# A change to a kernel

A Trainium2 kernel in raw Bass. Each change is traced through the code before it is run; then its result is given, and at the end why.

## The inputs

From the reference program:

~~~python
D_MODEL = 1024
BATCH = 1
SEQ = 256
DEPTH = 2
MEM_LEN = 256
EPS = 1e-6
BLOCK_Q = 128
CONV_W = 3
CONV_CH = D_MODEL // 2
DIFF_HEADS = 4
DIFF_HEAD_DIM = 64
DIFF_V_DIM = 2 * DIFF_HEAD_DIM
DIFF_QK = DIFF_HEADS * 2 * DIFF_HEAD_DIM
DIFF_WIDTH = DIFF_HEADS * DIFF_V_DIM
EVEN_IN = 3 * CONV_CH + 2 * DIFF_QK + DIFF_WIDTH
EVEN_OUT = CONV_CH + DIFF_WIDTH
SB_HEADS = 16
SB_HEAD_DIM = D_MODEL // SB_HEADS
X_HEADS = 4
X_HEAD_DIM = D_MODEL // X_HEADS
D_FF = 2816
N_EVEN = (DEPTH + 1) // 2
N_ODD = DEPTH // 2
N_A_LAYERS = DEPTH // 2
N_B_LAYERS = DEPTH - N_A_LAYERS
A_HEADS = 8
A_HEAD_DIM = 128
A_WIDTH = A_HEADS * A_HEAD_DIM
A_CONV = 4
A_CHUNK = 64
B_HEADS = 16
B_GROUPS = 2
B_HPG = B_HEADS // B_GROUPS
B_HEAD_DIM = 64
B_WIDTH = B_HEADS * B_HEAD_DIM
N_BRANCH = 3
L_CMP = 32
CMP_STRIDE = 16
CMP_HIDDEN = 256
L_SLC = 64
N_SEL = 16
WINDOW = 512
Q_BLOCK = 64
NUM_BUCKETS = 32
MAX_DISTANCE = 128
NEG_INF = -1e30
SEL_BOOST = 1e9
_drawn_inputs = setup_inputs
def setup_inputs(seed=0):
    out = dict(first_inputs(seed))
    for name, value in second_inputs(seed + 1).items():
        if name != "x":
            out[name + "_2"] = value
    return out
def setup_inputs(seed=0):
    import zlib
    import numpy as np
    out = dict(_drawn_inputs(seed))
    spreads = {}
    factors = {'norm_xattn': 8.0,
     'norm_mem': 8.0,
     'norm_ffn': 3.218,
     'even_q_gain': 6.369,
     'even_k_gain': 5.59,
     'even_subln': 5.102,
     'x_q_gain': 8.0,
     'x_k_gain': 8.0,
     'rel_bias_2': 8.0,
     'ada_b_2': 5.843,
     'norm_g_2': 8.0,
     'a_onorm_g_2': 8.0,
     'kv_norm_g_2': 8.0,
     'cmp_pos_k_2': 8.0,
     'cmp_pos_v_2': 8.0,
     'cmp_k_w1_2': 8.0,
     'cmp_k_w2_2': 8.0,
     'cmp_v_w1_2': 3.303,
     'cmp_v_w2_2': 2.799,
     'final_g_2': 2.96}
    for name, (base, spread) in spreads.items():
        noise = np.random.default_rng([zlib.crc32(name.encode()), seed]).standard_normal(out[name].shape)
        drawn = base * np.exp(spread * noise) if base else spread * noise
        out[name] = __import__('jax').numpy.asarray(drawn.astype(out[name].dtype))
    for name, factor in factors.items():
        out[name] = (out[name] * factor).astype(out[name].dtype)
    return out
~~~

## The kernel

This version passes the check below. Parts that the changes do not touch are left out, as marked.

~~~python
import math
from contextlib import ExitStack
import numpy as np
import concourse.bass as bass
from concourse import mybir
F32 = mybir.dt.float32
F32R = mybir.dt.float32r
I32 = mybir.dt.int32
ACT = mybir.ActivationFunctionType
ALU = mybir.AluOpType
AX = mybir.AxisListType.X
P = 128
# ... lines 13 to 15 left out
KC = D // P
# ... lines 17 to 21 left out
DIFF_HEADS, X_HEADS, SB_HEADS, A_HEADS, B_HEADS = 4, 4, 16, 8, 16
# ... lines 23 to 51 left out
    seg("even_t", tiles("even_w_in", 0, 0, 20))
# ... lines 53 to 75 left out
PCOLS, _at = {}, 0
for _name, _n in [("x", 0), ("norm_mix", 16), ("norm_xattn", 16), ("norm_mem", 16), ("norm_ffn", 16),
                  ("even_conv", 12), ("even_q_gain", 1), ("even_k_gain", 1), ("even_subln", 1),
                  ("x_q_gain", 4), ("x_k_gain", 4), ("ffn_conv", 2 * 3 * 2 * FC), ("lam", 4), ("c", 8),
# ... lines 80 to 82 left out
    PCOLS[_name] = _at
    _at += _n
NPAR = _at
N_FIRST, N_CONST = 9, 35
BUCKET_COLS = 512 + 528
def build(nc, xT, memT, ws, par, onehot, toeplitz, ada_dram, outT, last=None):
    ctx = ExitStack()
    with ctx:
        def sb(name, shape, dt=F32):
            return ctx.enter_context(nc.sbuf_tensor(name, shape, dt))
        def sem(name):
            return ctx.enter_context(nc.semaphore(name))
        X = sb("X", [P, KC, T])
        par_sb = sb("par_sb", [P, NPAR])
# ... lines 97 to 101 left out
        raw = sb("raw", [P, 4, 1024])
        WH = sb("WH", [P, 4, 1024], F32R)
        WL = sb("WL", [P, 4, 1024], F32R)
        PR = sb("PR", [P, 32, T])
        V = sb("V", [P, QT, D])
        OT = sb("OT", [P, KC, T])
        E = sb("E", [P, 4, 512])
        PT = sb("PT", [P, 2, 512])
        G = sb("G", [P, 7, 4, T])
# ... lines 111 to 121 left out
        small = sb("small", [P, 192])
        COL = sb("COL", [P, 2, P])
        OH = sb("OH", [NUM_BUCKETS, BUCKET_COLS])
        eps_col, eps_sub, eps_128 = (small[:, 36 + i:37 + i] for i in range(3))
        memS = G[:, 0:2, :, :].rearrange("p a b t -> p (a b) t")
        banks = [ctx.enter_context(nc.psum_tensor(f"bank{i}", [P, 512], F32)) for i in range(4)]
        down = ctx.enter_context(nc.psum_tensor("down", [P, 4, 512], F32))
        hi = [down[:, i, :] for i in range(4)]
        def pcol(name, i=0, lo=0, hi_=P):
            at = PCOLS[name] + i
            return par_sb[lo:hi_, at:at + 1] if isinstance(at, int) else par_sb[lo:hi_, bass.ds(at, 1)]
        def row(buf, m):
            return buf[:, m, :] if isinstance(m, int) else buf[:, bass.ds(m, 1), :].rearrange("p a t -> p (a t)")
        kinds = {}
        class Sig:
            def __init__(self, name, count):
                if name not in kinds:
                    kinds[name] = [sem(name), 0]
                self.sem, self.base = kinds[name]
                kinds[name][1] += count
        def after(eng, sig, n):
            eng.wait_ge(sig.sem, sig.base + n)
        def inc(ins, sig):
            ins.then_inc(sig.sem, 1)
        raw_landed = [sem(f"raw_landed{r}") for r in range(4)]
        high_ready = sem("high_ready")
        low_ready = sem("low_ready")
        slot_done = sem("slot_done")
        evac_done = sem("evac_done")
        params_in, x_in, mem_in = sem("params_in"), sem("x_in"), sem("mem_in")
        out_stored, buckets_in = sem("out_stored"), sem("buckets_in")
        total = TOTAL if last is None else SEGS[last][0] + SEGS[last][1]
        class Seg:
            def __init__(self, name, e0):
                self.s0, self.n = SEGS[name]
                self.e0 = e0
        S, evacs = {}, 0
        for name in SEGS:
# ... lines 160 to 164 left out
        def split_high(act, s, j):
            if isinstance(s, int) and s + 3 >= total:
                return
            r = (j + 3) % 4
            act.wait_ge(raw_landed[r], landed(s + 3, r))
            nc.scalar.copy(WH[:, r, :], raw[:, r, :]).then_inc(high_ready, 1)
        def split_low(dve, s, j):
            if isinstance(s, int) and s + 3 >= total:
                return
            r = (j + 3) % 4
            dve.wait_ge(high_ready, s + 4)
            nc.vector.tensor_tensor(WL[:, r, :], raw[:, r, :], WH[:, r, :].bitcast(F32),
                                    ALU.subtract).then_inc(low_ready, 1)
# ... lines 178 to 188 left out
        def lin_pe(pe, seg, ready, hook=None):
            if seg.e0:
                pe.wait_ge(evac_done, seg.e0)
            def body(s, j, i):
                pe.wait_ge(low_ready, s + 1)
                if not isinstance(i, int) or i >= 4:
                    pe.wait_ge(evac_done, seg.e0 + i - 3)
                w_hi = WH[:, j, :].rearrange("p (k m) -> p k m", k=KC)
                w_lo = WL[:, j, :].rearrange("p (k m) -> p k m", k=KC)
                out = banks[j][:, 0:T]
                for k in range(KC):
                    if isinstance(i, int) and i == 0:
# ... lines 201 to 205 left out
                mm.then_inc(slot_done, 1)
# ... lines 207 to 209 left out
        def lin_act(act, seg, evac=None, late=None, lag=2, hook=None):
            def body(s, j, i):
                if not isinstance(s, int) or s > 0:
                    act.wait_ge(slot_done, s)
                if late and (not isinstance(i, int) or i >= lag):
                    act.wait_ge(evac_done, seg.e0 + i - lag + 1)
                split_high(act, s, j)
                if evac and (not isinstance(i, int) or i > 0):
                    evac(i - 1, (j + 3) % 4)
                if late and (not isinstance(i, int) or i >= lag):
# ... lines 220 to 222 left out
            slots_of(act, seg, body)
            if evac:
                act.wait_ge(slot_done, seg.s0 + seg.n)
                evac(seg.n - 1, (seg.s0 + seg.n - 1) % 4)
            if late:
# ... lines 228 to 236 stand in the diff
                if hook:
                    hook(i)
            slots_of(dve, seg, body)
            if evac:
                dve.wait_ge(slot_done, seg.s0 + seg.n)
                evac(seg.n - 1, (seg.s0 + seg.n - 1) % 4)
        def evac_copy(dst, m0, scale=1.0, func=ACT.Copy):
            def evac(i, j):
                nc.scalar.activation(row(dst, m0 + i), banks[j][:, 0:T], func, scale=scale).then_inc(evac_done, 1)
            return evac
        def evac_residual(gate=None):
            def evac(i, j):
                if gate is None:
                    ins = nc.vector.tensor_tensor(row(X, i), banks[j][:, 0:T], row(X, i), ALU.add)
                else:
                    ins = nc.vector.scalar_tensor_tensor(row(X, i), banks[j][:, 0:T], gate(i), row(X, i),
                                                         ALU.mult, ALU.add)
                ins.then_inc(evac_done, 1)
            return evac
        def linn_pe(pe, seg, ready, hook=None):
            ready(pe, KC - 1)
            pe.wait_ge(evac_done, seg.e0)
            for i in range(seg.n):
                s, j, kk, g = seg.s0 + i, (seg.s0 + i) % 4, i % 4, i // 4
                pe.wait_ge(low_ready, s + 1)
                for t in range(QT):
                    for k2 in range(2):
                        k = 2 * kk + k2
                        w_hi = WH[:, j, k2 * 512:k2 * 512 + 512]
                        w_lo = WL[:, j, k2 * 512:k2 * 512 + 512]
# ... lines 267 to 271 left out
                mm.then_inc(slot_done, 1)
                if hook:
                    hook(i)
        def linn_act(act, seg, dst, hook=None):
            def take(g):
                for t in range(QT):
                    for c in range(2):
                        nc.scalar.copy(dst[:, t, 512 * g + T * c:512 * g + T * c + T],
                                       banks[2 * (g % 2) + t][:, T * c:T * c + T]).then_inc(evac_done, 1)
            for i in range(seg.n):
                act.wait_ge(slot_done, seg.s0 + i)
# ... lines 283 to 287 left out
            act.wait_ge(slot_done, seg.s0 + seg.n)
            take(seg.n // 4 - 1)
        class Norm:
            def __init__(self, shift=False, per=2, root=True):
# ... lines 292 to 295 left out
                self.h, self.l = (Sig(name, KC // self.split_per) for name in ("norm_high", "norm_low"))
        def log_exp():
            nc.scalar.preload_act_table_set("natural_log_exp_and_others")
        def norm_square(n, src, c):
            k = slice(n.per * c, n.per * c + n.per)
            inc(nc.scalar.activation(SQ[:, k, :], src[:, k, :], ACT.Square), n.sq)
        def norm_mean(pe, n, c):
            after(pe, n.sq, c + 1)
            for k in range(n.per * c, n.per * c + n.per):
                mm = pe.matmul(hi[0][:, 0:T], mean_d[:, :], SQ[:, k, :], start=(k == 0), stop=(k == KC - 1),
                               skip_group_check=True)
            if k == KC - 1:
                inc(mm, n.ss)
# ... lines 309 to 313 left out
        def norm_scale(n, src, gain, k):
            inc(nc.vector.scalar_tensor_tensor(TT[:, k, :], src[:, k, :], gain(k), NR[:, :], ALU.mult, ALU.mult), n.t)
        def norm_high(act, n, shift=None):
            for c in range(KC // n.split_per):
# ... lines 318 to 320 left out
                else:
                    inc(nc.scalar.copy(hH[:, 2 * c:2 * c + 2, :], TT[:, 2 * c:2 * c + 2, :]), n.h)
        def norm_low(dve, n, c, shift=None):
            after(dve, n.h, c + 1)
            if n.shift:
                inc(nc.vector.scalar_tensor_tensor(hL[:, c, :], TT[:, c, :], shift(c), hH[:, c, :].bitcast(F32),
                                                   ALU.add, ALU.subtract), n.l)
            else:
                inc(nc.vector.tensor_tensor(hL[:, 2 * c:2 * c + 2, :], TT[:, 2 * c:2 * c + 2, :],
                                            hH[:, 2 * c:2 * c + 2, :].bitcast(F32), ALU.subtract), n.l)
        def norm_dve(dve, n, src, gain, shift=None, dst=True):
            after(dve, n.root, 1)
            m = 2 // n.split_per
            for c in range(KC // 2 + 1):
                if c < KC // 2:
                    for k in (2 * c, 2 * c + 1):
                        norm_scale(n, src, gain, k)
                if c and dst:
                    for i in range(m * (c - 1), m * c):
                        norm_low(dve, n, i, shift)
# ... lines 341 to 363 stand in the diff
            norm_mean(pe, n, KC - 2)
            norm_mean(pe, n, KC - 1)
        class Split:
            def __init__(self):
                self.h, self.l = Sig("split_high", 4), Sig("split_low", 4)
        def split_pair_high(n, c):
            inc(nc.scalar.copy(hH[:, 2 * c:2 * c + 2, :], OT[:, 2 * c:2 * c + 2, :]), n.h)
        def split_pair_low(dve, n, c):
            after(dve, n.h, c + 1)
            inc(nc.vector.tensor_tensor(hL[:, 2 * c:2 * c + 2, :], OT[:, 2 * c:2 * c + 2, :],
                                        hH[:, 2 * c:2 * c + 2, :].bitcast(F32), ALU.subtract), n.l)
# ... lines 375 to 407 left out
        def heads_act(act, n, ready, first=0):
            log_exp()
            for step in range(first, len(n.items) + 2):
                if step < len(n.items):
                    ready(act, step)
                    heads_square(act, n, step)
                if step - 2 >= first:
                    heads_rsqrt(act, n, step - 2)
# ... lines 416 to 428 left out
        def heads_pe(pe, n, first=0):
            for i in range(first, len(n.items)):
# ... lines 431 to 433 left out
        def heads_scale(dve, n, i):
            src, gain, _, _ = n.items[i]
            r = heads_root(n, i)
            after(dve, n.root, i + 1)
            for c in range(2):
                rc = r[:, 0:T] if n.pair else r[:, T * c:T * c + T]
                if gain is None:
                    inc(nc.vector.tensor_tensor(src[:, c, :], src[:, c, :], rc, ALU.mult), n.done)
                else:
                    inc(nc.vector.scalar_tensor_tensor(src[:, c, :], src[:, c, :], gain(c), rc,
                                                       ALU.mult, ALU.mult), n.done)
        def heads_dve(dve, n, first=0):
            for i in range(first, len(n.items)):
# ... lines 447 to 458 left out
            return hook
        def behind_dve(dve, n, square_at):
            return lambda i: [heads_scale(dve, n, m) for m, at in square_at if i == at + 3]
        def heads_ready(n):
# ... lines 463 to 469 stand in the diff
                self.take, self.negbias, self.factor, self.sums = take, negbias, factor, sums
                self.scored = Sig("attn_scored", n)
                self.biased = Sig("attn_biased", 2 * n if negbias else 0)
                self.least = Sig("attn_least", 2 * n)
# ... lines 474 to 480 left out
        def attn_pe(pe, a, ready):
            ready(pe)
            w = a.shape["width"]
            for step in range(a.n + LP):
                if step < a.n:
                    if step >= 2:
                        after(pe, a.biased if a.negbias else a.exped, 2 * (step - 1))
                    inc(a.scores(pe, step, hi[step % 2]), a.scored)
                u = step - LT
# ... lines 490 to 497 left out
                u = step - LP
# ... lines 499 to 504 left out
        def attn_dve(dve, a):
            for step in range(a.n + 1):
                u = step
                if u < a.n:
# ... lines 509 to 511 left out
                    src = hi[u % 2]
                    if a.negbias:
                        for (r0, r1), nb in zip(a.shape["rows"], a.negbias(u)):
                            inc(nc.vector.tensor_tensor(E[:, u % 4, r0:r1], src[:, r0:r1], nb, ALU.add), a.biased)
                        src = E[:, u % 4, :]
                    for q, (r0, r1) in enumerate(a.shape["rows"]):
                        if a.negbias:
                            after(dve, a.biased, 2 * u + q + 1)
                        inc(nc.vector.tensor_reduce(small[:, 2 * (u % 4) + q:2 * (u % 4) + q + 1],
                                                    src[:, r0:r1], AX, ALU.min), a.least)
                u = step - 1
                if u >= 0 and not a.sums:
                    after(dve, a.exped, 2 * u + 2)
                    r = small[:, 16 + 2 * (u % 4):18 + 2 * (u % 4)]
                    inc(nc.vector.reciprocal(r, small[:, 8 + 2 * (u % 4):10 + 2 * (u % 4)]), a.rcp)
# ... lines 527 to 533 left out
        def attn_act(act, a, then=None):
            w = a.shape["width"]
            for step in range(a.n + LP + 1):
                u = step
                if u < a.n:
                    src = E[:, u % 4, :] if a.negbias else hi[u % 2]
# ... lines 540 to 563 left out
        ada_taken, ada_stored, ada_loaded = sem("ada_taken"), sem("ada_stored"), sem("ada_loaded")
# ... lines 565 to 586 left out
        def ffn_pe(pe, f, ready):
            pe.wait_ge(evac_done, f.e0)
            after(pe, ada, 3)
            def ada_slot(s, j, kk):
                pe.wait_ge(low_ready, s + 1)
# ... lines 592 to 596 left out
                mm.then_inc(slot_done, 1)
# ... lines 598 to 605 left out
            def up(s, j, half, bank):
                pe.wait_ge(low_ready, s + 1)
# ... lines 608 to 617 left out
                mm.then_inc(slot_done, 1)
            def down_of(s, j, c, cu, last=False):
                pe.wait_ge(low_ready, s + 1)
                after(pe, f.lo, c + 1)
                for m in range(KC):
                    out = down[:, m // 2, T * (m % 2):T * (m % 2) + T]
                    w = slice(P * m, P * m + P)
                    pe.matmul(out, WH[:, j, w], aH[:, cu % 2, :], start=False, stop=False, skip_group_check=True)
                    pe.matmul(out, WH[:, j, w], aL[:, cu % 2, :], start=False, stop=False, skip_group_check=True)
                    mm = pe.matmul(out, WL[:, j, w], aH[:, cu % 2, :], start=False, stop=last, skip_group_check=True)
                mm.then_inc(slot_done, 1)
# ... lines 629 to 644 left out
        def ffn_act(act, f):
# ... lines 646 to 653 left out
            def high(c, cu):
                after(act, f.act, c + 1)
                inc(nc.scalar.copy(aH[:, cu % 2, :], upA[:, cu % 2, :]), f.h)
            def step(s, p):
                act.wait_ge(slot_done, s)
                split_high(act, s, p)
            def take(g):
                if not isinstance(g, int) or g > 0:
                    act.wait_ge(ada_stored, g * 16)
                nc.scalar.copy(ada_row, banks[2][0:2, :]).then_inc(ada_taken, 1)
            s = f.seg.s0
            step(s, s % 4)
            step(s + 1, (s + 1) % 4)
            norm_root(act, n_ffn[f.l])
            norm_high(act, n_ffn[f.l])
            step(s + 2, (s + 2) % 4)
            step(s + 3, (s + 3) % 4)
            act.wait_ge(slot_done, s + 4)
            take(6 * f.l)
            for k in range(2 * LAG):
                s = f.s1 + k
                step(s, s % 4)
# ... lines 676 to 678 left out
            def body(s, p, c, u, g):
                step(s, p)
                scaled(c + 1, u + 1)
                act.wait_ge(slot_done, s + 1)
                if u == 3:
                    take(g)
                split_high(act, s + 1, (p + 1) % 4)
                gate(c + 1, u + 1)
                step(s + 2, (p + 2) % 4)
                high(c + 1, u + 1)
# ... lines 689 to 698 stand in the diff
            def conv(c, cu):
                after(dve, f.scaled, 2 * c + 2)
                for half in range(2):
                    y = upY[:, 2 * (cu % 2) + half, :]
                    u = banks[cu % 2][:, T * half:T * half + T]
# ... lines 704 to 716 left out
            def low(c, cu):
                after(dve, f.h, c + 1)
                inc(nc.vector.tensor_tensor(aL[:, cu % 2, :], upA[:, cu % 2, :], aH[:, cu % 2, :].bitcast(F32),
                                            ALU.subtract), f.lo)
            s, l = f.seg.s0, f.l
            split_low(dve, s, s % 4)
            split_low(dve, s + 1, (s + 1) % 4)
            norm_dve(dve, n_ffn[l], X, lambda k: pcol("norm_ffn", 8 * l + k))
            split_low(dve, s + 2, (s + 2) % 4)
            split_low(dve, s + 3, (s + 3) % 4)
            for k in range(2 * LAG):
                s = f.s1 + k
                split_low(dve, s, s % 4)
# ... lines 730 to 732 left out
            def body(s, p, c, u, g):
                split_low(dve, s, p)
                conv(c + 1, u + 1)
                split_low(dve, s + 1, (p + 1) % 4)
                gated(c + 1, u + 1)
                split_low(dve, s + 2, (p + 2) % 4)
                low(c + 1, u + 1)
# ... lines 740 to 749 stand in the diff
                inc(nc.vector.tensor_tensor(X[:, 2 * i:2 * i + 2, :].rearrange("p a t -> p (a t)"), hi[i][:, :],
                                            X[:, 2 * i:2 * i + 2, :].rearrange("p a t -> p (a t)"), ALU.add), f.out)
        def ffn_ready(f):
            return lambda eng: after(eng, f.out, 4)
        SW = 384
# ... lines 755 to 761 left out
        class Stick:
            def __init__(self):
# ... lines 764 to 767 left out
                self.sp, self.masked, self.sums = Sig("stick_softplus", n), Sig("stick_masked", n), Sig("stick_sums", n)
                self.arg, self.w, self.pv, self.out = (Sig("stick_arg", n), Sig("stick_weights", n),
                                                       Sig("stick_pv", n), Sig("stick_out", n))
        def stick_pe(pe, n, ready):
            ready(pe)
            for step in range(n.n + 2):
                c = step
# ... lines 775 to 785 left out
                c = step - 1
                if 0 <= c < n.n:
                    after(pe, n.masked, c + 1)
                    for h in range(2):
                        z, sp = hi[2 * (c % 2) + h], stick[1][:, c % 2, h, :]
                        pe.matmul(z[:, 0:T], neg_tri, sp[:, 0:T], start=False, stop=False, skip_group_check=True)
                        pe.matmul(z[:, P:T], neg_ones, sp[:, T:SW], start=False, stop=False, skip_group_check=True)
                        mm = pe.matmul(z[:, T:SW], neg_tri, sp[:, T:SW], start=False, stop=True,
                                       skip_group_check=True)
                    inc(mm, n.sums)
                c = step - 2
# ... lines 797 to 809 left out
        def stick_dve(dve, n):
            for c in range(n.n):
                z = down[:, 2 * (c % 2):2 * (c % 2) + 2, 0:SW]
                a, sp, w = (x[:, c % 2] for x in stick)
# ... lines 814 to 816 left out
                inc(nc.vector.scalar_tensor_tensor(sp, z, 0.0, a, ALU.max, ALU.add), n.sp)
                after(dve, n.sp, c + 1)
                inc(nc.vector.tensor_tensor(sp, sp, both(strict01), ALU.mult), n.masked)
# ... lines 820 to 851 left out
        def silu_of_c_act(act):
            act.wait_ge(params_in, 16)
# ... lines 854 to 937 left out
        def conv4_scale(i, j):
            inc(nc.scalar.activation(row(PR, i), banks[j][:, 0:T], ACT.Copy, scale=pcol("a_conv", 4 * i + 3)),
# ... lines 940 to 942 left out
        def conv4_dve(dve, seg):
            def tap(i, j, d):
                y = PR[:, i, d:T] if isinstance(i, int) else PR[:, bass.ds(i, 1), d:T].rearrange("p a t -> p (a t)")
                ins = nc.vector.scalar_tensor_tensor(y, banks[j][:, 0:T - d], pcol("a_conv", 4 * i + 3 - d), y,
                                                     ALU.mult, ALU.add)
                ins.then_inc(evac_done, 1) if d == 3 else inc(ins, gcv_tap)
            def body(s, j, i, split=True):
                static = isinstance(i, int)
# ... lines 951 to 956 left out
                if split:
                    split_low(dve, s, j)
# ... lines 959 to 969 left out
        H8 = A_HEADS
        dcol = Sig("delta_columns", 3)
        dbc, dgram, ddiff, dexp = (Sig("delta_spread", H8), Sig("delta_gram", H8), Sig("delta_diff", 2 * H8),
                                   Sig("delta_decay", 2 * H8))
        dmask, dmat, dturn, dtok = (Sig("delta_masked", H8), Sig("delta_matrices", 4 * H8), Sig("delta_turned", H8),
                                    Sig("delta_token", 4 * H8))
        def delta_pe(pe):
# ... lines 977 to 980 left out
            for h in range(H8):
                sp_, gm = hi[h % 2], banks[h % 2]
                kT, qT, vT = PR[:, 8 + h, :], PR[:, h, :], PR[:, 16 + h, :]
                if h >= 2:
                    after(pe, dmat, 4 * (h - 1))
                for at, r in ((0, 32 + h), (T, h)):
                    mm = pe.matmul(sp_[:, at:at + T], ident[0:64, r:r + 1].to_broadcast([64, P]), BG[0:64, :],
                                   start=True, stop=True, skip_group_check=True)
                inc(mm, dbc)
# ... lines 990 to 997 left out
                for i, src in enumerate((kT, vT)):
                    for n in range(2):
                        mm = pe.transpose(banks[2][:, T * i + P * n:T * i + P * n + P], src[:, P * n:P * n + P], ident)
                inc(mm, dturn)
        def delta_dve(dve):
            after(dve, dcol, 1)
            inc(nc.vector.tensor_copy(COL[:, :, 0:104], hi[3][:, 0:T].rearrange("p (n r) -> p n r", n=2)[:, :, 0:104]),
# ... lines 1005 to 1017 stand in the diff
                after(dve, dgram, h + 1)
                after(dve, dmask, h + 1)
                m2, a2 = MT[:, 2 * h:2 * h + 2, :], attnT[:, 2 * h:2 * h + 2, :]
                g4 = gm[:, :].rearrange("p (w n i) -> p w n i", w=2, n=2)
                inc(nc.vector.tensor_tensor(a2, g4[:, 1], d2, ALU.mult), dmat)
                inc(nc.vector.tensor_tensor(m2, g4[:, 0], d2, ALU.mult), dmat)
                after(dve, dmat, 4 * h + 2)
                inc(nc.vector.tensor_tensor(m2, m2, sp_[:, T:2 * T].rearrange("p (n i) -> p n i", n=2), ALU.mult),
                    dmat)
                inc(nc.vector.tensor_tensor(qdec[:, h, :], PR[:, h, P:T], diff_[:, T:T + P], ALU.mult), dmat)
        def delta_act(act):
            after(act, dcol, 3)
            for h in range(H8):
                sp_ = hi[h % 2]
                diff_ = OT[:, 2 + 2 * (h % 2):4 + 2 * (h % 2), :].rearrange("p a t -> p (a t)")
                after(act, ddiff, 2 * h + 2)
                if h >= 2:
                    after(act, dmat, 4 * (h - 1))
                inc(nc.scalar.activation(diff_[:, 0:T], diff_[:, 0:T], ACT.Exp), dexp)
                inc(nc.scalar.activation(diff_[:, T:T + P], sp_[:, P:T], ACT.Exp), dexp)
                after(act, dturn, h + 1)
                kt = banks[2]
                for n in range(2):
                    inc(nc.scalar.mul(vb[:, 2 * h + n, :], kt[:, T + P * n:T + P * n + P], COL[:, n, h:h + 1]), dtok)
                inc(nc.scalar.mul(kdec[:, h, :], kt[:, 0:P], COL[:, 0, 64 + h:65 + h]), dtok)
                inc(nc.scalar.mul(kbe[:, h, :], kt[:, P:T], COL[:, 1, 104 + h:105 + h]), dtok)
# ... lines 1044 to 1077 left out
        def levels_act(act):
            after(act, lx, 2 * NG)
            for l in range(1, NL):
                for g in range(NG):
# ... lines 1082 to 1085 left out
                    inc(nc.scalar.copy(grp(T1, g), hi[g].rearrange("p (u i) -> p u i", u=4)), lt)
# ... lines 1087 to 1173 left out
        gain_q = small[:, 24:25]
        gain_xq = [small[:, 25 + i:26 + i] for i in range(4)]
        lam_prod, lam_exp, neg_lam = small[0:64, 30:32], small[:, 32:34], small[:, 34:35]
        const_done = sem("const_done")
        gains_done = sem("gains_done")
        mask_step = sem("mask_step")
        lam_step = sem("lam_step")
# ... lines 1181 to 1207 left out
        n_mix, n_mem, n_x, n_ffn, mix_split, x_split = [], [], [], [], [], []
        for _ in range(2):
            for norms in (n_mix, n_mem, n_x, n_ffn):
# ... lines 1211 to 1213 left out
        diff_qk = Heads([(chunks2(PR, 12 + 2 * i), (lambda c: gain_q) if i < 2 else (lambda c: pcol("even_k_gain")),
                          mean_64, eps_col) for i in range(4)])
        diff = Attn(2 * DIFF_HEADS, CAUSAL, diff_scores, diff_pv, 2,
                    take=lambda g, bank: nc.scalar.copy(OT[:, 4 + g, :], bank[:, 0:T]),
                    negbias=lambda u: (alibi[u // 2][:, P:T], alibi[u // 2][:, :]),
                    factor=lambda u: neg_lam if u % 2 else None)
        subln = Heads([(chunks2(OT, 4 + 2 * i), lambda c: pcol("even_subln"), mean_sub, eps_sub)
                       for i in range(2)])
        conv = Sig("mixer_conv", 16)
        x_qk = [Heads([(chunks2(PR, 2 * (i % 4) + (0 if i < 4 else 8)),
                        (lambda c, l=l: pcol("x_k_gain", 2 * l + c)) if i < 4 else (lambda c, l=l: gain_xq[2 * l + c]),
                        mean_256, eps_col) for i in range(8)], pair=True) for l in range(2)]
        x_attn = [Attn(X_HEADS, FULL, x_scores, x_pv, 1,
                       take=lambda g, bank: nc.scalar.copy(OT[:, 2 * g:2 * g + 2, :].rearrange("p a t -> p (a t)"),
# ... lines 1228 to 1233 left out
        def squares(act, n, ready):
            log_exp()
            for c in range(4):
                ready(act, c)
                norm_square(n, X, c)
        def means(pe, n):
            for c in range(KC // n.per):
                norm_mean(pe, n, c)
        qk_at = [(i, i) for i in range(4)]
        def even_pe(pe):
            means(pe, n_mix[0])
            lin_pe(pe, S["even_t"], normed(n_mix[0]))
            pe.wait_ge(const_done, N_CONST)
            linn_pe(pe, S["even_v"], normed(n_mix[0]), behind_pe(pe, diff_qk, qk_at))
            heads_pe(pe, diff_qk, 3)
            pe.wait_ge(lam_step, 1)
            after(pe, diff_qk.var, 2)
            pe.matmul(hi[1][:, 0:2], ones[0:64, :], lam_prod, start=True, stop=True).then_inc(lam_step, 1)
            attn_pe(pe, diff, lambda e: (heads_ready(diff_qk)(e), e.wait_ge(lam_step, 3)))
# ... lines 1253 to 1261 stand in the diff
            heads_rsqrt(act, diff_qk, 2)
            heads_rsqrt(act, diff_qk, 3)
            act.wait_ge(lam_step, 2)
            nc.scalar.activation(lam_exp, hi[1][:, 0:2], ACT.Exp).then_inc(lam_step, 1)
            attn_act(act, diff)
            heads_act(act, subln, lambda e, i: after(e, diff.out, 2 * i + 2))
# ... lines 1268 to 1277 stand in the diff
                split_low(dve, S["even_v"].s0 + i, (S["even_v"].s0 + i) % 4)
                hook(i)
            for i in (1, 2, 3):
                heads_scale(dve, diff_qk, i)
            dve.wait_ge(lam_step, 3)
            nc.vector.scalar_tensor_tensor(neg_lam, lam_exp[:, 1:2], LAM_INIT, lam_exp[:, 0:1],
                                           ALU.subtract, ALU.subtract).then_inc(lam_step, 1)
# ... lines 1285 to 1288 left out
            lin_dve(dve, S["even_o"], evac_residual(),
                    early_dve(dve, n_mem[0], memS, lambda k: pcol("norm_mem", k)))
        def level_masks(dve):
            dve.wait_ge(const_done, N_CONST)
# ... lines 1293 to 1304 left out
        def even_pool(pool):
            evacuated("even_t")(pool)
            after(pool, n_mix[0].l, 4)
            inc(nc.gpsimd.tensor_tensor(TT[:, 0:4, :], PR[:, 4:8, :], PR[:, 8:12, :], ALU.mult), conv)
            after(pool, conv, 1)
            for c in range(4):
                inc(nc.gpsimd.tensor_scalar(TT[:, 4 + c, :], TT[:, c, :], pcol("even_conv", 3 * c + 2), None,
                                            ALU.mult), conv)
            for d in (1, 2):
                after(pool, conv, 5 * d)
                for c in range(4):
                    inc(nc.gpsimd.tensor_scalar(OT[:, c, :], TT[:, c, :], pcol("even_conv", 3 * c + 2 - d), None,
# ... lines 1317 to 1319 left out
                inc(nc.gpsimd.tensor_tensor(y, y, OT[:, 0:4, 0:T - d], ALU.add), conv)
            after(pool, conv, 15)
            inc(nc.gpsimd.tensor_tensor(OT[:, 0:4, :], TT[:, 4:8, :], PR[:, 0:4, :], ALU.mult), conv)
        k_at = [(m, m + 1) for m in range(4)]
        q_at = [(4 + m, 2 * m + 2) for m in range(4)]
        def mem_pe(pe, l):
            lin_pe(pe, S[f"xk{l}"], normed(n_mem[l]), early_pe(pe, n_x[l]))
            linn_pe(pe, S[f"xv{l}"], normed(n_mem[l]), behind_pe(pe, x_qk[l], k_at))
            lin_pe(pe, S[f"xq{l}"], normed(n_x[l]), behind_pe(pe, x_qk[l], q_at))
# ... lines 1329 to 1331 left out
        def used(name):
            return lambda eng: eng.wait_ge(slot_done, S[name].s0 + S[name].n)
        def mem_act(act, l, before):
            used(before)(act)
            norm_high(act, n_mem[l])
            x_ready = evacuated(before)
            x_ready(act)
            lin_act(act, S[f"xk{l}"], evac_copy(PR, 0), hook=early_act(act, n_x[l], X))
            linn_act(act, S[f"xv{l}"], V, behind_act(act, x_qk[l], k_at, evacuated(f"xk{l}")))
            norm_high(act, n_x[l])
            lin_act(act, S[f"xq{l}"], evac_copy(PR, 8),
                    hook=behind_act(act, x_qk[l], q_at, lambda e, m: e.wait_ge(evac_done, S[f"xq{l}"].e0 + 2 * m - 6)))
            evacuated(f"xq{l}")(act)
            heads_square(act, x_qk[l], 7)
            heads_rsqrt(act, x_qk[l], 6)
            heads_rsqrt(act, x_qk[l], 7)
            if l:
                act.wait_ge(ada_stored, 16 * (ADA_GROUPS // 2))
# ... lines 1350 to 1361 stand in the diff
            split_dve(dve, x_split[l])
            lin_dve(dve, S[f"xo{l}"], evac_residual())
        def odd_pe(pe):
            lin_pe(pe, S["odd_q"], normed(n_mix[1]))
            lin_pe(pe, S["odd_k"], never)
            linn_pe(pe, S["odd_v"], normed(n_mix[1]))
            stick_pe(pe, stk, evacuated("odd_v"))
            lin_pe(pe, S["odd_o"], split_ready(mix_split[1], stk.out, stk.n, S["odd_o"]), early_pe(pe, n_mem[1]))
        def odd_act(act):
            norm_root(act, n_mix[1])
            norm_high(act, n_mix[1])
# ... lines 1373 to 1376 left out
            lin_act(act, S["odd_o"], hook=early_act(act, n_mem[1], memS))
        def odd_dve(dve):
            norm_dve(dve, n_mix[1], X, lambda k: pcol("norm_mix", 8 + k))
            lin_dve(dve, S["odd_q"])
            lin_dve(dve, S["odd_k"])
            lin_dve(dve, S["odd_v"])
            stick_dve(dve, stk)
            split_dve(dve, mix_split[1])
            lin_dve(dve, S["odd_o"], evac_residual(),
                    early_dve(dve, n_mem[1], memS, lambda k: pcol("norm_mem", 8 + k)))
# ... lines 1387 to 1389 left out
        o_norm = Heads([(chunks2(OT, 2 * i), lambda c: pcol("onorm"), mean_128, eps_col) for i in range(4)])
# ... lines 1391 to 1407 left out
        def delta_layer_act(act):
# ... lines 1409 to 1411 left out
            lin_act(act, S["a_ba"], lambda i, j: nc.scalar.copy(BG, banks[j][:, 0:T]).then_inc(evac_done, 1))
# ... lines 1413 to 1425 left out
            lin_act(act, S["a_o"], late=lambda i: norm_square(n_kv, X, i))
            norm_root(act, n_kv)
            norm_high(act, n_kv)
        def delta_layer_dve(dve):
            norm_dve(dve, n_mod[0], X, lambda k: gain_mod[:, k:k + 1], shift_of(0))
            lin_dve(dve, S["a_ba"])
# ... lines 1432 to 1470 left out
        line_stored, bias_in = sem("bias_line_stored"), sem("bias_in")
# ... lines 1472 to 1483 left out
        def bias_act(act):
# ... lines 1485 to 1493 left out
            src = bass.AP(tensor=toeplitz.tensor, offset=0, ap=[[1, P], [512, B_HEADS], [1, T]])
            act.dma_start(TB, src).then_inc(bias_in, 16)
# ... lines 1496 to 1533 left out
        def cmp1_pe(pe):
            seg = S["cmp1"]
            after(pe, bsplit, 4)
            for i in range(seg.n):
                s, j, n, a = seg.s0 + i, (seg.s0 + i) % 4, i % 4, i // 4
                pe.wait_ge(low_ready, s + 1)
# ... lines 1540 to 1547 left out
                mm.then_inc(slot_done, 1)
        def cmp1_act(act):
            seg = S["cmp1"]
            for i in range(seg.n + 1):
                act.wait_ge(slot_done, seg.s0 + i)
# ... lines 1553 to 1735 left out
        def combine_dve(dve):
# ... lines 1737 to 1741 left out
            for c in range(8):
# ... lines 1743 to 1752 left out
                inc(nc.vector.tensor_tensor(OT[:, c, :], OT[:, c, :], OB[:, 16 + c, :], ALU.add), gy)
# ... lines 1754 to 1769 left out
        def nsa_act(act):
# ... lines 1771 to 1782 left out
            lin_act(act, S["b_o"], late=lambda i: norm_square(n_final, X, i))
# ... lines 1784 to 1789 left out
        def nsa_dve(dve):
            after(dve, bias_g, 1)
            inc(nc.vector.memset(P0[0:B_HEADS, 0:P - 1], NEG), bias_g)
            def scale(i):
                for k in range(2 * i - 4, 2 * i - 2):
                    if 2 <= i <= 5:
                        norm_scale(n_mod[1], X, lambda k: gain_mod[:, 8 + k:9 + k], k)
            lin_dve(dve, S["kv"], hook=scale)
            for c in range(KC):
                norm_low(dve, n_mod[1], c, shift_of(1))
            lin_dve(dve, S["b_q"], hook=kv_dve(dve))
            lin_dve(dve, S["cmp1"])
            lin_dve(dve, S["b_z"], hook=cmp2_dve(dve))
            lin_dve(dve, S["b_g"])
# ... lines 1804 to 1811 left out
            lin_dve(dve, S["b_o"], evac_residual(gate_of(1)))
            norm_dve(dve, n_final, X, lambda k: pcol("final", k), dst=False)
# ... lines 1814 to 1817 left out
                      delta_layer_act, nsa_act]
        dve_phases = [even_dve, lambda e: mem_dve(e, 0), lambda e: ffn_dve(e, ffn[0]),
                      odd_dve, lambda e: mem_dve(e, 1), lambda e: ffn_dve(e, ffn[1]),
                      ada_dve, delta_layer_dve, nsa_dve]
        block = ctx.enter_context(nc.Block())
        @block.sync
        def _(sp):
            for c in range(4):
                sp.dma_start(X[:, 2 * c:2 * c + 2, :], xT[:, 2 * c:2 * c + 2, :]).then_inc(x_in, 16)
            sp.dma_start(par_sb[:, :], par).then_inc(params_in, 16)
            def load(s, r):
                src = ws[s] if isinstance(s, int) else ws[bass.ds(s, 1)].rearrange("a p n -> (a p) n")
                sp.dma_start(raw[:, r, :], src).then_inc(raw_landed[r], 16)
            for s in range(4):
                load(s, s)
            sp.dma_start(memS, memT).then_inc(mem_in, 16)
            sp.dma_start(OH[:, :], onehot).then_inc(buckets_in, 16)
            with sp.Fori(1, total // 4) as it:
                for r in range(4):
                    sp.wait_ge(low_ready, it * 4 + (r - 3))
                    load(it * 4 + r, r)
            for s in range(total // 4 * 4, total):
                sp.wait_ge(low_ready, s - 3)
                load(s, s % 4)
            for k in range(KC):
                after(sp, n_final.t, k + 1)
                sp.dma_start(outT[:, k, :], TT[:, k, :]).then_inc(out_stored, 16)
            sp.wait_ge(out_stored, 16 * KC)
        @block.gpsimd
        def _(pool):
            n = [0]
            def made(ins):
                ins.then_inc(const_done, 1)
                n[0] += 1
                pool.wait_ge(const_done, n[0])
# ... lines 1853 to 1856 left out
            assert n[0] == N_FIRST
# ... lines 1858 to 1888 left out
            even_pool(pool)
            ada_store(pool, ffn[0])
            ada_store(pool, ffn[1])
            ada_load(pool)
# ... lines 1893 to 1919 stand in the diff
        def _(pe):
            pe.wait_ge(const_done, N_FIRST)
            for phase in pe_phases:
                phase(pe)
# ... lines 1924 to 1944 left out
def pack_params(w):
    par = np.zeros((P, NPAR), np.float32)
    def put(name, a, lo=0):
        par[lo:lo + a.shape[0], PCOLS[name]:PCOLS[name] + a.shape[1]] = a
    for name in ("norm_mix", "norm_xattn", "norm_mem", "norm_ffn"):
# ... lines 1950 to 1956 left out
    for to, name in (("even_q_gain", "even_q_gain"), ("even_k_gain", "even_k_gain")):
# ... lines 1958 to 1960 left out
    put("x_q_gain", columns(w["x_q_gain"]))
# ... lines 1962 to 1968 left out
    for to, name in (("pos_k", "cmp_pos_k_2"), ("pos_v", "cmp_pos_v_2")):
# ... lines 1970 to 1983 left out
def kernel(**inputs):
# ... lines 1985 to 1997 left out
    toeplitz = nc.dram_tensor("toeplitz_dram", (B_HEADS, 512), F32, kind="Internal").ap()
# ... lines 1999 to 2004 left out
~~~

## The check

Each version is built for the chip and then run in the instruction-level simulator with its race detector on. The run must end, and the outputs must be finite and agree with the reference within bounds. A version can fail by a data race, a semaphore race, a deadlock, NaN or inf, wrong values, a read of memory that it has not written, or a refusal by the build. The simulator fills memory that was never written with NaN and refuses most reads of bytes that still belong to an earlier tile.

## Change 1, to the kernel above

~~~diff
--- before.py
+++ after.py
@@ -228,9 +228,10 @@
                 for i in range(seg.n - lag, seg.n):
                     act.wait_ge(evac_done, seg.e0 + i + 1)
                     late(i)
-        def lin_dve(dve, seg, evac=None, hook=None):
+        def lin_dve(dve, seg, evac=None, hook=None, first=0):
             def body(s, j, i):
-                split_low(dve, s, j)
+                if not isinstance(i, int) or i >= first:
+                    split_low(dve, s, j)
                 if evac and (not isinstance(i, int) or i > 0):
                     dve.wait_ge(slot_done, s)
                     evac(i - 1, (j + 3) % 4)
@@ -341,23 +342,30 @@
         def normed(n):
             return lambda eng, k: after(eng, n.l, k // n.split_per + 1) if k % n.split_per == 0 or k == KC - 1 else None
         def early_pe(pe, n):
-            return lambda i: norm_mean(pe, n, i - 2) if 2 <= i <= 5 else None
+            return lambda i: norm_mean(pe, n, i - 1) if 1 <= i <= 4 else None
         def early_act(act, n, src):
             def hook(i):
                 if i == 0:
                     log_exp()
                 if i < 4:
                     norm_square(n, src, i)
-                if i == 6:
+                if i == 5:
                     norm_root(act, n)
             return hook
         def early_dve(dve, n, src, gain):
             def hook(i):
-                if i == 7:
+                if i == 6:
                     after(dve, n.root, 1)
-                    for k in range(KC):
+                if i in (6, 7):
+                    for k in range(3 * i - 18, 3 * i - 15):
                         norm_scale(n, src, gain, k)
             return hook
+        def late_dve(dve, n, src, gain):
+            for c in range(4):
+                norm_low(dve, n, c)
+                if c == 0:
+                    for k in (6, 7):
+                        norm_scale(n, src, gain, k)
         def tail_pe(pe, n):
             return lambda i: norm_mean(pe, n, i - 2) if i >= 2 else None
         def tail_mean(pe, n):
@@ -463,7 +471,7 @@
             return lambda eng: after(eng, n.done, 2 * len(n.items))
         CAUSAL = dict(width=384, rows=[(0, 128), (128, 384)], to=[0, 1, 2])
         FULL = dict(width=512, rows=[(0, 256), (256, 512)], to=[0, 2, 1, 3])
-        LT, LP = 2, 3
+        LT, LP = 2, 4
         class Attn:
             def __init__(self, n, shape, scores, pv, per_out, take, negbias=None, factor=None, sums=None):
                 self.n, self.shape, self.scores, self.pv, self.per_out = n, shape, scores, pv, per_out
@@ -689,10 +697,11 @@
                 step(s + 3, (p + 3) % 4)
             ffn_walk(act, f, body)
             s = f.seg.s0 + f.seg.n - 2
-            step(s, s % 4)
+            act.wait_ge(slot_done, s - 1)
             scaled(FC - 1, FC - 1)
             gate(FC - 1, FC - 1)
             high(FC - 1, FC - 1)
+            step(s, s % 4)
             step(s + 1, (s + 1) % 4)
             squares(act, f.next_norm(), lambda e, c: after(e, f.out, c + 1))
         def ffn_dve(dve, f):
@@ -740,10 +749,10 @@
                 split_low(dve, s + 3, (p + 3) % 4)
             ffn_walk(dve, f, body)
             s = f.seg.s0 + f.seg.n - 2
-            split_low(dve, s, s % 4)
             conv(FC - 1, FC - 1)
             gated(FC - 1, FC - 1)
             low(FC - 1, FC - 1)
+            split_low(dve, s, s % 4)
             split_low(dve, s + 1, (s + 1) % 4)
             dve.wait_ge(slot_done, s + 2)
             for i in range(4):
@@ -1005,13 +1014,20 @@
                 dcol)
             after(dve, dcol, 2)
             inc(nc.vector.tensor_tensor(COL[:, 1, 104:112], COL[:, 1, 0:8], COL[:, 1, 96:104], ALU.mult), dcol)
+            def differences(h):
+                after(dve, dbc, h + 1)
+                if h >= 2:
+                    after(dve, dmat, 4 * (h - 1))
+                for n in range(2):
+                    inc(nc.vector.tensor_scalar(
+                        OT[:, 2 + 2 * (h % 2), P * n:P * n + P], hi[h % 2][:, P * n:P * n + P],
+                        COL[:, n, 32 + h:33 + h], 0.0, ALU.subtract, ALU.min), ddiff)
+            differences(0)
             for h in range(H8):
                 sp_, gm = hi[h % 2], banks[h % 2]
                 diff_ = OT[:, 2 + 2 * (h % 2):4 + 2 * (h % 2), :].rearrange("p a t -> p (a t)")
-                after(dve, dbc, h + 1)
-                for n in range(2):
-                    inc(nc.vector.tensor_scalar(diff_[:, P * n:P * n + P], sp_[:, P * n:P * n + P],
-                                                COL[:, n, 32 + h:33 + h], 0.0, ALU.subtract, ALU.min), ddiff)
+                if h + 1 < H8:
+                    differences(h + 1)
                 after(dve, dexp, 2 * h + 2)
                 d2 = diff_[:, 0:T].rearrange("p (n i) -> p n i", n=2)
                 inc(nc.vector.tensor_tensor(d2, d2, causal.unsqueeze(1).to_broadcast([P, 2, P]), ALU.mult), dmask)
@@ -1253,9 +1269,20 @@
             heads_pe(pe, subln)
             lin_pe(pe, S["even_o"], split_ready(mix_split[0]), early_pe(pe, n_mem[0]))
         def even_act(act):
+            def first_high(s):
+                act.wait_ge(raw_landed[s], 16)
+                nc.scalar.copy(WH[:, s, :], raw[:, s, :]).then_inc(high_ready, 1)
+            act.wait_ge(const_done, N_FIRST)
             squares(act, n_mix[0], lambda e, c: e.wait_ge(x_in, 16 * (c + 1)))
+            first_high(0)
             norm_root(act, n_mix[0])
             norm_high(act, n_mix[0])
+            first_high(1)
+            first_high(2)
+            act.wait_ge(params_in, 16)
+            q, xq = PCOLS["even_q_gain"], PCOLS["x_q_gain"]
+            nc.scalar.mul(gain_q, par_sb[:, q:q + 1], -0.125).then_inc(gains_done, 1)
+            nc.scalar.mul(small[:, 25:29], par_sb[:, xq:xq + 4], -0.0625).then_inc(gains_done, 1)
             silu_of_c_act(act)
             lin_act(act, S["even_t"], evac_copy(PR, 0))
             linn_act(act, S["even_v"], V, behind_act(act, diff_qk, qk_at, evacuated("even_t")))
@@ -1268,10 +1295,19 @@
             split_act(act, mix_split[0], lambda e, c: after(e, conv, 16) if c < 2 else after(e, subln.done, 2 * c - 2))
             lin_act(act, S["even_o"], hook=early_act(act, n_mem[0], memS))
         def even_dve(dve):
+            def first_low(s):
+                dve.wait_ge(high_ready, s + 1)
+                nc.vector.tensor_tensor(WL[:, s, :], raw[:, s, :], WH[:, s, :].bitcast(F32),
+                                        ALU.subtract).then_inc(low_ready, 1)
+            first_low(0)
             norm_dve(dve, n_mix[0], X, lambda k: pcol("norm_mix", k))
+            first_low(1)
+            first_low(2)
+            split_low(dve, 0, 0)
             level_masks(dve)
             silu_of_c_dve(dve)
-            lin_dve(dve, S["even_t"])
+            lin_dve(dve, S["even_t"], first=1)
+            dve.wait_ge(gains_done, 2)
             evacuated("even_t")(dve)
             hook = behind_dve(dve, diff_qk, qk_at)
             for i in range(S["even_v"].n):
@@ -1350,12 +1386,10 @@
             attn_act(act, x_attn[l], lambda g: (after(act, x_attn[l].out, g + 1), split_pair_high(x_split[l], g)))
             lin_act(act, S[f"xo{l}"], late=lambda i: norm_square(n_ffn[l], X, i))
         def mem_dve(dve, l):
-            for c in range(4):
-                norm_low(dve, n_mem[l], c)
+            late_dve(dve, n_mem[l], memS, lambda k: pcol("norm_mem", 8 * l + k))
             lin_dve(dve, S[f"xk{l}"], hook=early_dve(dve, n_x[l], X, lambda k: pcol("norm_xattn", 8 * l + k)))
             lin_dve(dve, S[f"xv{l}"], hook=behind_dve(dve, x_qk[l], k_at))
-            for c in range(4):
-                norm_low(dve, n_x[l], c)
+            late_dve(dve, n_x[l], X, lambda k: pcol("norm_xattn", 8 * l + k))
             lin_dve(dve, S[f"xq{l}"], hook=behind_dve(dve, x_qk[l], q_at))
             heads_dve(dve, x_qk[l], 6)
             attn_dve(dve, x_attn[l])
@@ -1893,27 +1927,13 @@
             nsa_pool(pool)
         @block.scalar
         def _(act):
-            act.wait_ge(raw_landed[0], 16)
-            for s in range(3):
-                act.wait_ge(raw_landed[s], 16)
-                nc.scalar.copy(WH[:, s, :], raw[:, s, :]).then_inc(high_ready, 1)
-            act.wait_ge(params_in, 16)
-            q, xq = PCOLS["even_q_gain"], PCOLS["x_q_gain"]
-            nc.scalar.mul(gain_q, par_sb[:, q:q + 1], -0.125).then_inc(gains_done, 1)
-            nc.scalar.mul(small[:, 25:29], par_sb[:, xq:xq + 4], -0.0625).then_inc(gains_done, 1)
-            act.wait_ge(const_done, N_FIRST)
             for phase in act_phases:
                 phase(act)
         @block.vector
         def _(dve):
-            for s in range(3):
-                dve.wait_ge(high_ready, s + 1)
-                nc.vector.tensor_tensor(WL[:, s, :], raw[:, s, :], WH[:, s, :].bitcast(F32),
-                                        ALU.subtract).then_inc(low_ready, 1)
             dve.wait_ge(params_in, 16)
             lam = par_sb[0:64, PCOLS["lam"]:PCOLS["lam"] + 4].rearrange("p (a b) -> p a b", b=2)
             nc.vector.tensor_tensor(lam_prod, lam[:, :, 0], lam[:, :, 1], ALU.mult).then_inc(lam_step, 1)
-            dve.wait_ge(gains_done, 2)
             for phase in dve_phases:
                 phase(dve)
         @block.tensor
~~~

### Trace

1. The hunks, in order.
- `lin_dve` gains `first`, which skips early `split_low` calls.
- `early_pe`, `early_act` and `early_dve` shift by one slot. `norm_scale` for k = 6, 7 moves into `late_dve` (TT, NR, hH, hL, `hi[0]`).
- `LP` goes from 3 to 4 (E, PT, attention banks).
- The tails of `ffn_act` and `ffn_dve` move the next-to-last slot's step behind scaled/gate/high and conv/gated/low (`slot_done`, `banks[1]`, upA, aH, aL).
- `delta_dve` computes `differences(h + 1)` one head ahead (OT rows, `hi`).
- The prologue's first three weight splits and the gains move into `even_act` and `even_dve` (WH, WL, `high_ready`, `low_ready`, `gains_done`).
- `mem_dve` calls `late_dve`.

2. Prologue: are the counts still right? ACT gives `high_ready` 1, then the norm, then 2 and 3, and `lin_act` at s=0 gives 4. DVE gives `low_ready` 1 from `first_low(0)`, 2 and 3 after `norm_dve`, and 4 from `split_low(dve, 0, 0)`, which writes WL[3]. With `first=1` slot 3 is not split twice, and trip i=1 waits `high_ready` 5 as before.
PE's first mean needs only `n.sq` and constants, so there is no cycle with `norm_root`. The DVE wait for `high_ready` 4 now stands before `silu_of_c_dve`, while ACT passes `silu_of_c_act` first. If that ACT routine waited on DVE's half, this would hang; its body is left out.
The gain columns are read first by `heads_scale`, behind `dve.wait_ge(gains_done, 2)`. `params_in` is still waited on by ACT and DVE ahead of their reads.

3. Early norms. PE hook 1 waits `n.sq` 1, which ACT issues in trip 0. PE hook 4 waits count 4, from ACT trip 3. ACT trip 5 runs `norm_root`, and its `n.ss` comes from PE hook 4. DVE trip 6 scales k = 0..2 and trip 7 scales k = 3..5. `late_dve` scales 6 and 7 after low(0).
`norm_high` c=0 has its two scales already, and DVE's low(0) waits only for that one, so c=3 can still be reached: `n.t` gets to 8 before low(3). No cycle.
Could `norm_root(n_x)` overwrite NR before the late n_mem scales read it? PE's xk waits n_mem's `n.l` to 4, which DVE posts after scales 6 and 7, and `n.ss` follows on PE. That orders it. For n_x, NR must survive xv's head norms; the storage behind `heads_root` is left out.

4. `LP = 4`. At PE step s the order is scores(s), transposes of s-2, product of s-4. PT has two slots. With LP=3 the product of u-2 was issued before the transpose of u; now it comes after. A copy into PT[u % 2] therefore needs its own wait on the product. That wait would be in omitted lines, so this stays open. With such a wait there is no cycle through PT: of the copies, the product of s-4 needs only the older one.

5. Delta. `differences(0)` runs first, then trip h computes h+1. For h+1 = 2 the wait is `dmat` 4, all of head 0, which DVE issued in trip 0. For h+1 = 7 it is `dmat` 24, from heads 0..5, already issued when trip 6 begins. The rows alternate between OT 2 and 4 and `hi` between 0 and 1, so head h's data are not overwritten. PE's `dbc` for h+1 waits `dmat` 4h, which is issued by the end of trip h-1. ACT's wait for `ddiff` 2h+2 remains a count of DVE increments in order. This closes on `after(dve, dmat, 4 * (h - 1))`.

6. FFN slot layout. `FC` is 2816/128 = 22. `take(6 * f.l)` means six ada groups per layer, 24 ada slots: four up front and one in each of 20 bodies. Each body has four slots: one ada, two up, one down.
ACT's body waits `slot_done` s+1 before `take(g)` at u == 3, so the ada slot is slot s itself. Two down slots, of chunks 20 and 21, form the tail. The last body is c = 19, which does up(21) and down(19).
The PE walk is left out, but the new tail runs `scaled(FC - 1, FC - 1)` after only `act.wait_ge(slot_done, s - 1)`. That covers slots up to s-2. It suits the order ada, up, up, down, in which slot s-1 is down(19).

7. Question: who reads aH when `high(21)` writes it? `high` is printed whole: `after(act, f.act, c + 1)`, then a copy into `aH[:, cu % 2, :]`. For 21 that is aH[1]. `down_of` for chunk 19 reads `aH[:, cu % 2, :]`, also aH[1], in slot s-1.
Its completion is announced only by `mm.then_inc(slot_done, 1)`, bringing the count to s. Before the change `step(s, s % 4)` waited for that count ahead of `high`. Now it comes after.

8. Can another chain order them?
- A middle body, c=10: `high(11)` comes after `step(s + 2)`, which waits `slot_done` s+2 and so covers down(9) in slot s-1. The loop is safe.
- In the tail, ACT's last wait is the body's `step(s + 3)`, also equal to `slot_done` s_tail-1, so the new explicit wait adds nothing.
- `f.act` comes from DVE. Its conv waits `f.scaled`, an ACT signal that derives from up(21), in slots before down(19). DVE's last `split_low` waits `high_ready`, given by ACT with the same s_tail-1 evidence. Neither printed chain contains down(19)'s completion.
- PE order does not help: the copy is on another engine, and the Trainium skill's architecture page says engines are parallel and ordered only by semaphores.

9. The same applies to aL. `low(21)` writes aL[1] after `f.h`, while down(19)'s second matmul of each m reads aL[1]. DVE reaches its `slot_done` wait only after the low, and its `split_low(dve, s, s % 4)`, which waits `high_ready` behind ACT's `step(s, s % 4)`, now also stands after the low, so nothing bounds down(19).

10. Does another layout save it? If down stood before the ups, slot s-1 would be the second up half of chunk 21. Then `scaled` and conv would read `banks[1]` while PE may still write it, unless `scaled` has its own wait in omitted lines. The order with down last is the one that fits the chosen `s - 1`, and it leaves aH and aL open.

11. Weighing. The counts in the prologue, norm and delta hunks close; PT and `heads_root` rest on unseen lines. The firmest finding is the write-after-read on aH[1], with aL[1] beside it, in the first FFN tail. It is an ordering loss and not a hang. Values may still come out right in time, but a detector that follows semaphores should report it. Forecast: a data race on aH between ACT's `high(21)` and PE's down(19).

Verdict before the run: it fails with a data race (chance of passing: 19 in 100).

### Result

The version failed with a semaphore race.

~~~text
SemaphoreRace: Activation (I-361) waits for semaphore $109 x_in >= 16, which can be met by SP (I-52) (incremented it to 16) and also by SP (I-55) (incremented it to 64): on hardware the wait may pass after either.
~~~

## Trying a fix

ACT's I-361 waits for `x_in` 16, the first wait of `squares`. SP queues four X loads of 16 each on `x_in`; I-52 takes it to 16 and I-55 to 64. Nothing orders I-55's increments after I-52's or after the wait, since each load is spread over engines, so 16 does not identify the first chunk. Before, `act.wait_ge(raw_landed[0], 16)` stood ahead, on a load queued behind all four; moving `squares` above it exposed the count. The repair here waits for all 64. Three new semaphores would keep chunk order, but omitted lines may use `x_in`. The same slip, work moved ahead of its ordering wait, stands in the FFN tail (steps 7 to 9): `high(FC - 1, FC - 1)` needs `slot_done` s again.

~~~diff
--- before.py
+++ after.py
@@ -701,4 +701,5 @@
             scaled(FC - 1, FC - 1)
             gate(FC - 1, FC - 1)
+            act.wait_ge(slot_done, s)
             high(FC - 1, FC - 1)
             step(s, s % 4)
@@ -1274,5 +1275,5 @@
                 nc.scalar.copy(WH[:, s, :], raw[:, s, :]).then_inc(high_ready, 1)
             act.wait_ge(const_done, N_FIRST)
-            squares(act, n_mix[0], lambda e, c: e.wait_ge(x_in, 16 * (c + 1)))
+            squares(act, n_mix[0], lambda e, c: e.wait_ge(x_in, 64))
             first_high(0)
             norm_root(act, n_mix[0])
~~~

At 64 every `x_in` increment is counted, so none can stand in for another, and X is whole before the first square. The squares still precede the weight splits. The added `slot_done` wait needs only slots before the tail, so it closes no cycle, and `f.h` carries its order to `low`. Left open are the PT reuse under `LP = 4`, the storage behind `heads_root` and the body of `silu_of_c_act`, any of which the first fault may have hidden. Chance of passing: 66 in 100.

The patched version passed the check.

The run confirms the repaired `x_in` wait, though not on a chip. `e.wait_ge(x_in, 64)` cures the race but adds more order than needed: the first square now waits for all four chunks, so their overlap with the loads is given up. A semaphore per chunk at the printed loads would keep it. The `slot_done` hunk was not tested alone and rests on the left-out FFN walk; that omitted lines use `x_in` was a guess.

## Why change 1 failed

The rule is in the Trainium skill's DMA page: each DMA posts its 16 in parts, engine by engine, so a shared count can fill before the first transfer has landed. An uncounted increment is safe when it is ordered after the wait or after the counted ones. Before the change, the waits on later loads likely had the count complete already. With `squares` moved ahead of those waits, a chip could square stale bytes of `X` (not run).

The trace in hindsight. Step 2 went wrong by what it left out. It recounted `high_ready`, `low_ready` and the gains after the prologue moved, but never visited the wait inside `squares(act, n_mix[0], ...)`. It treated the moved waits as bookkeeping of the weight slots and the gains. The `act.wait_ge(raw_landed[s], 16)` that moved behind `squares`, set beside the `.then_inc(x_in, 16)` in the loop of the sync block, showed a partial count with the loads still in flight.

Step 11 then said that the counts in the prologue close, which is false for `x_in`, and ranked a fault in the first FFN tail first, although the opening wait of the norm comes much earlier.

The fault of steps 7 to 9 was not reported by the failing run. The patched version does not have it: `act.wait_ge(slot_done, s)` now stands before `high(FC - 1, FC - 1)`. That also covers aL, because `low` waits on `f.h`. No run shows that race alone.

To carry over. When a change removes waits, or moves them behind a wait on a semaphore that several in-flight DMAs share, check whether those waits were what made its intermediate counts unambiguous; while such DMAs are in flight together, a partial count does not name a transfer, unless the later increments are ordered after the wait or after the counted ones.
